# A change to a kernel

A Trainium2 kernel in raw Bass. Each change is traced through the code before it is run; then its result is given, and at the end why.

## The inputs

From the reference program:

~~~python
D_MODEL = 1024
BATCH = 1
SEQ = 256
DEPTH = 1
N_Q_HEADS = 8
N_KV_HEADS = 4
GQA_GROUP = N_Q_HEADS // N_KV_HEADS
HEAD_DIM = 128
WINDOW = 128
BLOCK = 128
N_HALO = -(-WINDOW // BLOCK)
NEG_INF = -1e30
CONV_CH = D_MODEL
CONV_WIDTH = 31
CONV_PAD = (CONV_WIDTH - 1) // 2
CONV_IN_W = 2 * CONV_CH
Q_W = N_Q_HEADS * HEAD_DIM
KV_W = N_KV_HEADS * HEAD_DIM
GATE_W = 2 * D_MODEL
Q_OFF = CONV_IN_W
K_OFF = Q_OFF + Q_W
V_OFF = K_OFF + KV_W
G_OFF = V_OFF + KV_W
IN_WIDTH = G_OFF + GATE_W
N_GROUPS = 4
EXPERTS_PER_GROUP = 8
N_EXPERTS = N_GROUPS * EXPERTS_PER_GROUP
TOP_K = 2
EXPERT_HIDDEN = D_MODEL // 4
LN_EPS = 1e-5
DEEPNORM_ALPHA = (2.0 * DEPTH) ** 0.25
DEEPNORM_BETA = (8.0 * DEPTH) ** -0.25
kernel_name = "hybrid_conv_swa_hmoe_encoder"
_drawn_inputs = setup_inputs
def setup_inputs(seed: int = 0) -> dict:
    key = jax.random.key(seed)
    ks = jax.random.split(key, 24)
    L, D = DEPTH, D_MODEL
    f32 = jnp.float32
    def nrm(k, shape, scale):
        return jax.random.normal(k, shape, f32) * scale
    x = nrm(ks[0], (BATCH, SEQ, D), 1.0)
    w_in = nrm(ks[1], (L, D, IN_WIDTH), D ** -0.5)
    w_in = w_in.at[:, :, V_OFF:V_OFF + KV_W].multiply(DEEPNORM_BETA)
    return {
        "x": x,
        "w_in": w_in,
        "b_gate": nrm(ks[2], (L, GATE_W), 0.02),
        "w_dw": nrm(ks[3], (L, CONV_WIDTH, CONV_CH), CONV_WIDTH ** -0.5),
        "b_dw": nrm(ks[4], (L, CONV_CH), 0.02),
        "conv_ln_g": 1.0 + nrm(ks[5], (L, CONV_CH), 0.02),
        "conv_ln_b": nrm(ks[6], (L, CONV_CH), 0.02),
        "w_conv_proj": nrm(ks[7], (L, CONV_CH, D), CONV_CH ** -0.5),
        "attn_sink": nrm(ks[8], (L, N_Q_HEADS), 0.5),
        "w_attn_proj": nrm(ks[9], (L, Q_W, D), Q_W ** -0.5),
        "w_out": nrm(ks[10], (L, D, D), D ** -0.5 * DEEPNORM_BETA),
        "ln1_g": 1.0 + nrm(ks[11], (L, D), 0.02),
        "ln1_b": nrm(ks[12], (L, D), 0.02),
        "w_router_group": nrm(ks[13], (L, D, N_GROUPS), D ** -0.5),
        "b_router_group": nrm(ks[14], (L, N_GROUPS), 0.01),
        "w_router_expert": nrm(ks[15], (L, D, N_EXPERTS), D ** -0.5),
        "b_router_expert": nrm(ks[16], (L, N_EXPERTS), 0.01),
        "w_gate_up": nrm(ks[17], (L, N_EXPERTS, D, 2 * EXPERT_HIDDEN), D ** -0.5),
        "w_down": nrm(ks[18], (L, N_EXPERTS, EXPERT_HIDDEN, D), EXPERT_HIDDEN ** -0.5 * DEEPNORM_BETA),
        "ln2_g": 1.0 + nrm(ks[19], (L, D), 0.02),
        "ln2_b": nrm(ks[20], (L, D), 0.02),
    }
def setup_inputs(seed=0):
    import zlib
    import numpy as np
    out = dict(_drawn_inputs(seed))
    spreads = {}
    factors = {'b_gate': 8.0,
     'b_dw': 7.782,
     'conv_ln_g': 8.0,
     'conv_ln_b': 8.0,
     'attn_sink': 42.046,
     'b_router_group': 5.963,
     'b_router_expert': 17.347,
     'ln2_g': 8.122,
     'ln2_b': 8.38}
    for name, (base, spread) in spreads.items():
        noise = np.random.default_rng([zlib.crc32(name.encode()), seed]).standard_normal(out[name].shape)
        drawn = base * np.exp(spread * noise) if base else spread * noise
        out[name] = __import__('jax').numpy.asarray(drawn.astype(out[name].dtype))
    for name, factor in factors.items():
        out[name] = (out[name] * factor).astype(out[name].dtype)
    return out
~~~

## The kernel

This version passes the check below. Parts that the changes do not touch are left out, as marked.

~~~python
from contextlib import ExitStack
import concourse.bass as bass
import numpy as np
from concourse import mybir
F32 = mybir.dt.float32
F32R = mybir.dt.float32r
I32 = mybir.dt.int32
ALU = mybir.AluOpType
ACT = mybir.ActivationFunctionType
X_AXIS = mybir.AxisListType.X
P = 128
D = 1024
SEQ = 256
HEADS, KV_HEADS = 8, 4
# ... lines 15 to 17 left out
GROUPS, PER_GROUP = 4, 8
EXPERTS = GROUPS * PER_GROUP
HIDDEN = D // 4
# ... lines 21 to 26 left out
KT = D // P
TT = SEQ // P
HT = HIDDEN // P
LOGITS = GROUPS + EXPERTS
HALF_ROWS = P // 2
NEEDLES = 8
HALF = 512
ORDER = [c for i in range(KT) for c in (i, KT + i)]
ORDER += list(range(16, 32)) + list(range(40, 48)) + list(range(32, 40))
N_IN = len(ORDER)
B_ATTN, B_CONV, B_OUT = N_IN, N_IN + KT, N_IN + 2 * KT
N_BLOCKS = N_IN + 3 * KT
Q_BLOCK, V_BLOCK, GATE_BLOCK = 16, 28, 32
WARM_START, WARM_ROUTE, WARM_PLACE = 3, 3, 1
RAW = 4
# ... lines 42 to 44 left out
def taps_in(b):
# ... lines 46 to 48 left out
        return 7
    if b < 34:
        return 0
# ... lines 52 to 57 stand in the diff
def splits_before(b):
    return b - sum(n < b for n in NATIVE)
WIN = 64
PAIRS = EXPERTS // 2
WINDOWS = SEQ // WIN
ROUTED = 2 * SEQ
SLOTS = 4
GU_N = KT * 2 * HIDDEN
# ... lines 66 to 84 stand in the diff
C_END = C_TOKEN + TT
A_BGATE = 0
A_WDW = 16
# ... lines 88 to 105 left out
def encoder_kernel(nc, xT, x, consts, dists, chan, rows, w_in, w_attn, w_conv, w_out, ln1, ln2, w_router,
                   w_gate_up, w_down, out):
    with ExitStack() as ctx:
        def sb(name, shape, dt=F32):
            return ctx.enter_context(nc.sbuf_tensor(name, shape, dt))
        def sem(name):
            return ctx.enter_context(nc.semaphore(name))
        slots = sb("slots", [P, SLOTS, SLOT_N])
        extra = sb("extra", [P, 2, GU_HALF])
# ... lines 115 to 118 left out
        raw = sb("raw", [P, RAW, D])
        gates = sb("gates", [P, 18, SEQ])
# ... lines 121 to 144 left out
        info_sb = sb("info", [P, 2, TT, 6], F32R)
# ... lines 146 to 158 left out
        qT = carve(HEADS * SEQ).rearrange("p (i t) -> p i t", i=HEADS)
        v_sb = carve(TT * KV_HEADS * P).rearrange("p (t n) -> p t n", t=TT)
        prob = carve(HEADS * TT * SEQ).rearrange("p (h t n) -> p h t n", h=HEADS, t=TT)
        dist = carve(TT * SEQ)
# ... lines 163 to 170 stand in the diff
        masked = rt[:, 1:3, :, :].rearrange("p a t e -> p (a t e)")[:, 0:TT * (EXPERTS + NEEDLES)].rearrange(
            "p (t n) -> p t n", t=TT)
        parts = [kT[:, 0, i * P:(i + 1) * P] for i in range(TT)]
# ... lines 174 to 182 left out
        spare_sb = nc.alloc_sbuf_tensor_at("spare", [P, 2, GU_HALF], F32, offset=a_at)
        late_sb = nc.alloc_sbuf_tensor_at("late", [P, 2, GU_HALF], F32, offset=x_at)
        weight_sb = nc.alloc_sbuf_tensor_at("weights", [P, 2, TT, EXPERTS], F32R, offset=sig_at + 4 * SEQ)
        sums_sb = nc.alloc_sbuf_tensor_at("sums", [P, 2, P], F32R, offset=kT_at + 4 * 2 * SEQ)
# ... lines 187 to 198 stand in the diff
        gat = [gat_sb[:, i, :, :] for i in range(2)]
        swished, h_sb = pT[:, 1, 0, :], pT[:, 1, 1, :]
        warm = pT[:, 0, 0, :]
        hT = kT[:, 0, :].rearrange("p (k n) -> p k n", k=HT)
        tri_r, ones_r, onehot = sums_sb[:, 0, :], sums_sb[:, 1, :], onehot_sb[:]
        info = [info_sb[:, i, :, :] for i in range(2)]
        info_parts = [info_sb[:, i, :, 1:5].rearrange("p t (j n) -> p t j n", n=2) for i in range(2)]
        weight_hi, weight_lo = weight_sb[:, 0, :, :], weight_sb[:, 1, :, :]
        token = [kT[:, 1, 32 + i:33 + i] for i in range(2)]
        weight = [kT[:, 1, 34 + i:35 + i] for i in range(2)]
        both_parts = kT[:, 1, 36:38]
# ... lines 210 to 214 left out
        bank = [ctx.enter_context(nc.psum_tensor(f"bank{i}", [P, HALF], F32)) for i in range(8)]
# ... lines 216 to 226 left out
        logit_bank = bank[7][:, 0:TT * LOGITS].rearrange("p (t n) -> p t n", t=TT)
        lg = bank[7][:, P:P + TT * LOGITS].rearrange("p (t n) -> p t n", t=TT)
        group_key = rg[:, 2, :, :]
        largest = bank[7][:, 224:224 + TT * NEEDLES].rearrange("p (t n) -> p t n", t=TT)
        first_place = bank[7][:, 240:240 + TT * 4].rearrange("p (t n) -> p t n", t=TT)
# ... lines 232 to 244 stand in the diff
        x_hi_done, x_lo_done = sem("x_hi_done"), sem("x_lo_done")
        w_hi_done, w_lo_done = sem("w_hi_done"), sem("w_lo_done")
        block_done = sem("block_done")
# ... lines 248 to 255 left out
        pv_done, o_hi_done, o_lo_done = sem("pv_done"), sem("o_hi_done"), sem("o_lo_done")
# ... lines 257 to 260 left out
        std_done, scaled, silu_done, c_lo_done = (sem(n) for n in ("std_done", "scaled", "silu_done", "c_lo_done"))
# ... lines 262 to 266 left out
        out_done, r_copied, z_done, x1_set = (sem(n) for n in ("out_done", "r_copied", "z_done", "x1_set"))
# ... lines 268 to 275 left out
        compact_built, gathered, xgT_even, xgT_odd, pads_set = (
            sem(n) for n in ("compact_built", "gathered", "xgT_even", "xgT_odd", "pads_set"))
        xg_ready, gat_built, info_done, info_copied, scatter_built = (
            sem(n) for n in ("xg_ready", "gat_built", "info_done", "info_copied", "scatter_built"))
        gu_half_done, gu_done, swish_done, h_ready, h_turned, hT_copied = (
            sem(n) for n in ("gu_half_done", "gu_done", "swish_done", "h_ready", "h_turned", "hT_copied"))
        down_done, y_hi_done, y_lo_done, scattered = (
            sem(n) for n in ("down_done", "y_hi_done", "y_lo_done", "scattered"))
# ... lines 284 to 287 left out
        def from_pair(p, n):
            return not isinstance(p, int) or p >= n
        def is_pair(p, n):
            return isinstance(p, int) and p == n
        def ln1_gain(k):
# ... lines 293 to 300 stand in the diff
            if b < B_CONV:
                return w_attn[b - B_ATTN]
            if b < B_OUT:
# ... lines 304 to 315 left out
                eng.wait_ge(conv_gated, q - B_CONV // 2 + 1)
        block = ctx.enter_context(nc.Block())
        @block.sync
# ... lines 319 to 330 stand in the diff
            for b in range(2, N_BLOCKS):
                if b >= RAW and b - RAW in NATIVE:
                    sp.wait_ge(block_done, b - RAW + 1)
                elif b >= RAW:
                    sp.wait_ge(w_lo_done, 2 * splits_before(b - RAW) + 2)
                sp.dma_start(raw[:, b % RAW, :], block_of(b)).then_inc(raw_loaded[b % RAW], 16)
                if b == 2:
                    sp.dma_start(par[:], chan).then_inc(s_par, 16)
                    sp.dma_start(con[:], consts).then_inc(s_con, 16)
                    sp.dma_start(dist, dists).then_inc(s_dist, 16)
                    sp.dma_start(row[:], rows.broadcast_to([P, R_END])).then_inc(s_row, 16)
                if b == 10:
                    load_gate_up(0)
# ... lines 344 to 384 stand in the diff
                with sp.Fori(0, EXPERTS) as e:
                    sp.wait_ge(scattered, e * 2 + PAIRS)
                    sp.dma_start(slots[:, 0, 0:GU_N], w_gate_up[e]).then_inc(more_loaded, 16)
                    sp.dma_start(slots[:, 0, GU_N:SLOT_N], w_down[e]).then_inc(more_loaded, 16)
            def store(t, c):
                n = slice(c * HALF, (c + 1) * HALF)
                sp.dma_start(out[t * P:(t + 1) * P, n], xt[:, t, n]).then_inc(s_out, 16)
            sp.wait_ge(result, 1)
            store(0, 1)
            sp.wait_ge(result, 2)
            store(1, 0)
            sp.wait_ge(result_by_pool, 1)
            store(0, 0)
            sp.wait_ge(result, 3)
            store(1, 1)
            sp.wait_ge(s_out, 16 * 2 * TT)
        @block.gpsimd
        def _(pool):
# ... lines 403 to 406 left out
            nc.gpsimd.memset(mean_ones[:], 1.0 / D).then_inc(consts_set, 1)
            nc.gpsimd.memset(eps[:], LN_EPS).then_inc(consts_set, 1)
            def split_lo(b):
                n = splits_before(b)
                for h in range(2):
                    m = slice(h * HALF, (h + 1) * HALF)
                    pool.wait_ge(w_hi_done, 2 * n + h + 1)
                    nc.gpsimd.tensor_tensor(w_lo[:, n % SPLIT, m], raw[:, b % RAW, m],
                                            w_hi[:, n % SPLIT, m].bitcast(F32), ALU.subtract).then_inc(w_lo_done, 1)
# ... lines 416 to 428 left out
            for t in range(TT):
                nc.gpsimd.tensor_tensor(xt[:, t, :], xt[:, t, :], ln_rows[:, 0, :], ALU.mult).then_inc(x1_set, 1)
# ... lines 431 to 437 stand in the diff
                    at = pool.value_load(starts[0:1, w[0], w[1]], min_val=0, max_val=ROUTED)
                    ins = nc.gpsimd.tensor_copy(xg[u][:, :, j * WIN:(j + 1) * WIN], xgT[:, :, bass.ds(at, WIN)])
                ins.then_inc(xg_ready, 1)
            pool.wait_ge(pads_set, 1)
            pool.wait_ge(xgT_even, KT // 2)
            pool.wait_ge(xgT_odd, KT // 2)
            with pool.Fori(1, PAIRS // 2) as i:
                for u in range(2):
                    pool.wait_ge(gu_done, i * 2 + (u - 1))
                    take_tokens(u, (0, bass.ds(i * 4 + 2 * u, 1)), (0, bass.ds(i * 4 + (2 * u + 1), 1)))
            load = pool.value_load(load_i[0:1, 0:1], min_val=0, max_val=SEQ)
            with pool.If(load > WIN):
                with pool.Fori(0, EXPERTS) as e:
                    for u in range(2):
                        pool.wait_ge(gu_done, e * 2 + (PAIRS + u - 1))
                        take_tokens(u, (1 + 2 * u, bass.ds(e, 1)), (2 + 2 * u, bass.ds(e, 1)))
            first_half = xt[:, 0, 0:HALF]
            pool.wait_ge(s_ln2, 16)
            pool.wait_ge(last_z, 1)
            nc.gpsimd.tensor_tensor(first_half, first_half, ln2_rows[:, 0, 0:HALF], ALU.mult).then_inc(scaled_z, 1)
            pool.wait_ge(scaled_z, 1)
            nc.gpsimd.tensor_tensor(first_half, first_half, ln2_rows[:, 1, 0:HALF], ALU.add).then_inc(result_by_pool, 1)
        @block.scalar
        def _(act):
            def split_hi(b):
                act.wait_ge(raw_loaded[b % RAW], 16 * (b // RAW + 1))
                n = splits_before(b)
                for h in range(2):
# ... lines 466 to 470 left out
                    nc.scalar.copy(w_hi[:, n % SPLIT, m], raw[:, b % RAW, m]).then_inc(w_hi_done, 1)
            def evacuate(q):
# ... lines 473 to 478 left out
                elif V_BLOCK // 2 <= q < GATE_BLOCK // 2:
                    act.wait_ge(block_done, GATE_BLOCK)
                    nc.scalar.copy(v_sb[:, q - V_BLOCK // 2, :], src[:]).then_inc(qkv_copied, 1)
                elif q < GATE_BLOCK // 2:
                    n = 2 * (q - Q_BLOCK // 2)
                    dst = qT[:, n:n + 2, :] if n < HEADS else kT[:, n - 8:n - 6, :]
                    nc.scalar.copy(dst, src[:].rearrange("p (a t) -> p a t", a=2)).then_inc(qkv_copied, 1)
# ... lines 486 to 494 left out
                elif q >= B_CONV // 2:
                    m = q - B_CONV // 2
                    act.wait_ge(merged, m + 1)
                    nc.scalar.copy(a_hi[:, 2 * m:2 * m + 2, :], gates[:, 2 * m:2 * m + 2, :]).then_inc(m_hi_done, 1)
# ... lines 499 to 509 left out
            def copy_pT(h):
                act.wait_ge(p_turned, h + 1)
                if h >= 2:
                    act.wait_ge(pv_done, h - 1)
                nc.scalar.copy(pT[:, h % 2, :, :], t_bank[:].rearrange("p (a t) -> p a t", a=2)).then_inc(p_copied, 1)
            def split_o(h):
                act.wait_ge(pv_done, h + 1)
                nc.scalar.copy(a_hi[:, h, :], o_bank[h % 2][:, 0:SEQ]).then_inc(o_hi_done, 1)
            def conv_silu(tiles):
                act.wait_ge(x_lo_done, 2)
                act.wait_ge(block_done, N_IN)
                for i in tiles:
# ... lines 522 to 524 left out
                    nc.scalar.activation(acc[:, i, :], acc[:, i, :], ACT.Silu, scale=g, bias=c).then_inc(silu_done, 1)
            for c in range(2):
                act.wait_ge(s_xT[c], 16)
                nc.scalar.copy(x_hi[:, 4 * c:4 * c + 4, :], xT_raw[:, 4 * c:4 * c + 4, :]).then_inc(x_hi_done, 1)
# ... lines 529 to 566 left out
            def copy_r(n, t, c):
                act.wait_ge(out_done, n + 1)
                nc.scalar.copy(xt[:, t, c * HALF:(c + 1) * HALF], out_bank[2 * t + c][:]).then_inc(r_copied, 1)
# ... lines 570 to 577 left out
            def split_x1(t, c):
                m = slice(c * HALF, (c + 1) * HALF)
                nc.scalar.copy(x1_hi[:, t, m], xt[:, t, m]).then_inc(x1_hi_done, 1)
# ... lines 581 to 595 left out
            for t in range(TT):
                nc.scalar.activation(rt[:, 7, t, :], masked[:, t, 0:EXPERTS], ACT.Exp, bias=rs[:, 2, t:t + 1])
            nc.scalar.activation(rg[:, 1, :, :], rg[:, 0, :, :], ACT.Exp).then_inc(router_exp, 1)
            def copy_info(p, u):
                act.wait_ge(info_done, p + 1)
# ... lines 601 to 617 stand in the diff
                    act.wait_ge(down_done, 2 * p)
                nc.scalar.copy(hT, turn_bank[:, 0:HT * P].rearrange("p (k n) -> p k n", k=HT)).then_inc(hT_copied, 1)
            def split_y_hi(p):
                for c in range(2):
                    act.wait_ge(down_done, 2 * p + (c + 1))
                    if c == 0 and from_pair(p, 1):
# ... lines 624 to 630 stand in the diff
                                         bias=ln1_shift(k)).then_inc(xgT_even, 1)
# ... lines 632 to 643 stand in the diff
                act.wait_ge(first_gathered, c + 1)
                for k in (2 * c, 2 * c + 1):
                    src = first_bank[c][:, (k % 2) * SEQ:(k % 2 + 1) * SEQ].rearrange("p (u n) -> p u n", u=2)
                    ins = nc.scalar.activation(first_xg[:, k, :, :], src, ACT.Identity, scale=ln1_gain(k),
                                               bias=ln1_shift(k))
# ... lines 649 to 661 stand in the diff
                    for u in range(2):
                        n = e * 2 + (PAIRS + u)
                        copy_info(n, u)
                        swish(n)
                        copy_hT(n)
# ... lines 667 to 673 left out
        def _(dve):
# ... lines 675 to 735 left out
            def scale():
                dve.wait_ge(std_done, 1)
                chained(nc.vector.reciprocal(rstd_bank[:, 0:SEQ], sig[:, 0, :]))
                for m in range(0, KT, 2):
                    nc.vector.tensor_tensor(acc[:, m:m + 2, :], acc[:, m:m + 2, :],
                                            rstd_bank[:, 0:SEQ].unsqueeze(1).broadcast_to([P, 2, SEQ]),
                                            ALU.mult).then_inc(scaled, 1)
            def evacuate(q):
                src = pair_bank[q % PSUM_PAIRS]
                if q < Q_BLOCK // 2:
                    dve.wait_ge(sigmoid_done, q + 1)
                    nc.vector.tensor_tensor(h_pad[:, q, PAD:PAD + SEQ], src[:, 0:SEQ], sig[:, q % 2, :],
                                            ALU.mult).then_inc(glu_done, 1)
                    dve.wait_ge(glu_done, q + 1)
                elif N_IN // 2 <= q < B_CONV // 2:
# ... lines 751 to 754 left out
                    nc.vector.tensor_tensor(g, src[:].rearrange("p (a t) -> p a t", a=2), g,
                                            ALU.mult).then_inc(attn_gated, 1)
                elif q >= B_CONV // 2:
# ... lines 758 to 760 left out
                    nc.vector.tensor_tensor(g, src[:].rearrange("p (a t) -> p a t", a=2), g,
                                            ALU.mult).then_inc(conv_gated, 1)
# ... lines 763 to 769 left out
            def take_scores(h):
                dve.wait_ge(scores_done, h + 1)
                slope = 2.0 ** (-8.0 * (h + 1) / HEADS)
                nc.vector.scalar_tensor_tensor(prob[:, h, :, :].rearrange("p t n -> p (t n)"), dist, -slope / SCALE,
                                               score_bank[h % 2][:], ALU.mult, ALU.add).then_inc(scores_read, 1)
                if h % 2:
# ... lines 776 to 780 left out
                    nc.vector.scalar_tensor_tensor(
# ... lines 782 to 784 left out
                        ALU.mult, ALU.min).then_inc(neg_max_done, 1)
            def sinks():
                dve.wait_ge(neg_max_done, HEADS // 2)
# ... lines 788 to 791 left out
            def denominators():
                dve.wait_ge(exp_done, HEADS)
# ... lines 794 to 805 left out
            for b in range(N_BLOCKS):
# ... lines 807 to 860 left out
                if b == B_SILU + 2:
                    for i in range(KT):
                        dve.wait_ge(silu_done, i + 1)
                        nc.vector.tensor_tensor(x_lo[:, i, :], acc[:, i, :], x_hi[:, i, :].bitcast(F32),
                                                ALU.subtract).then_inc(c_lo_done, 1)
                if b in (B_OUT - 5, B_OUT - 3):
# ... lines 867 to 870 left out
                    for c in range(2):
                        nc.vector.tensor_scalar(out_bank[2 * t + c][:], xt[:, t, c * HALF:(c + 1) * HALF], ALPHA, None,
                                                ALU.mult).then_inc(residual_set, 1)
# ... lines 874 to 881 left out
            def shift(t, done):
                nc.vector.tensor_scalar(mv[:, t, 4:5], mv[:, t, 0:1], mv[:, t, 3:4], -1.0, ALU.mult,
                                        ALU.mult).then_inc(done, 1)
# ... lines 885 to 929 left out
            nc.vector.tensor_scalar(onehot, marked[:, :, 0:EXPERTS], NEVER, None, ALU.is_equal).then_inc(onehot_done, 1)
# ... lines 931 to 939 left out
            for t in range(TT):
                nc.vector.tensor_tensor(
                    first_places[:, t, :].rearrange("p (j s) -> p j s", j=4),
                    iota[:, 0:WIN].unsqueeze(1).broadcast_to([P, 4, WIN]),
                    first_place[:, t, :].unsqueeze(2).broadcast_to([P, 4, WIN]), ALU.is_equal).then_inc(first_built, 1)
# ... lines 945 to 954 left out
            def build_gather(p, u):
                if from_pair(p, 2):
                    dve.wait_ge(info_done, p - 1)
                two = bass.ds(p * 2, 2)
                nc.vector.tensor_tensor(
                    gat[u].rearrange("p t (j s) -> p t j s", j=2),
                    iota[:, 0:WIN].unsqueeze(1).unsqueeze(1).broadcast_to([P, TT, 2, WIN]),
                    place[:, :, two].unsqueeze(3).broadcast_to([P, TT, 2, WIN]), ALU.is_equal)
                for n, part in enumerate((weight_hi, weight_lo)):
                    ins = nc.vector.tensor_copy(info_parts[u][:, :, :, n], part[:, :, two])
                ins.then_inc(gat_built, 1)
            def build_more(e, n, u):
# ... lines 967 to 974 left out
                for j in range(2):
                    ins = nc.vector.scalar_tensor_tensor(
                        gat[u][:, :, j * WIN:(j + 1) * WIN],
                        iota[:, 0:WIN].unsqueeze(1).broadcast_to([P, TT, WIN]), float(WIN * (1 + 2 * u + j)),
                        more_place[:, :, j:j + 1].broadcast_to([P, TT, WIN]), ALU.add, ALU.is_equal)
                ins.then_inc(gat_built, 1)
            def gate_times_up(p, u):
                dve.wait_ge(swish_done, p + 1)
# ... lines 983 to 989 stand in the diff
                    dve.wait_ge(scattered, p - 1)
                nc.vector.tensor_scalar(scatter_matrix[u], iota[:, 0:SEQ], token[u], None,
                                        ALU.is_equal).then_inc(scatter_built, 1)
            def split_y_lo(p):
                for c in range(2):
                    n = slice(c * HALF, (c + 1) * HALF)
                    dve.wait_ge(y_hi_done, 2 * p + (c + 1))
# ... lines 997 to 1003 stand in the diff
                                            ALU.mult, ALU.add).then_inc(xgT_odd, 1)
                    if k >= 4:
# ... lines 1006 to 1017 stand in the diff
            build_gather(1, 1)
            dve.wait_ge(ranks_done, 2)
            chained(nc.vector.tensor_copy(rt[:, 9, 0, :], bank[5][:, 0:EXPERTS]))
            chained(nc.vector.tensor_tensor_scan(rt[:, 9, 1, :], ones[:, 0:EXPERTS], rt[:, 9, 0, :], 0.0,
                                                 ALU.mult, ALU.add))
# ... lines 1023 to 1032 left out
            for t in range(TT):
                if t == 0:
                    chained(nc.vector.tensor_reduce(load_f[:], rt[0:1, 9, 0, :], X_AXIS, ALU.max))
                nc.vector.scalar_tensor_tensor(compact[:, t, :], iota, rs[:, 14, t:t + 1], first_choice[:, t, :],
                                               ALU.is_equal, ALU.add).then_inc(compact_built, 1)
            for w in range(WINDOWS + 1):
                nc.vector.tensor_scalar(starts_f[:, w, :], rt[0:1, 9, 1, :], float(WIN * w), float(ROUTED),
                                        ALU.add, ALU.min)
            chained(nc.vector.tensor_copy(load_i[:], load_f[:]))
# ... lines 1042 to 1053 stand in the diff
                    for u in range(2):
                        n = e * 2 + (PAIRS + u)
                        build_more(e, n, u)
                        gate_times_up(n, u)
                        build_scatter(n, u)
                        split_y_lo(n)
                dve.wait_ge(scattered, PAIRS + 2 * EXPERTS)
# ... lines 1061 to 1071 left out
            dve.wait_ge(scattered, PAIRS)
            moments(1, 1, out_bank[3][:])
            dve.wait_ge(s_ln2, 16)
# ... lines 1075 to 1081 left out
        def _(pe):
            mm = nc.tensor.matmul
# ... lines 1084 to 1088 left out
            def column_block(b, hi, lo, tile_ready=None):
# ... lines 1090 to 1096 left out
                for k in range(KT):
                    if b not in NATIVE and k % 4 == 0:
                        pe.wait_ge(w_lo_done, 2 * n + k // 4 + 1)
# ... lines 1100 to 1112 left out
            def value_block(b):
                n = splits_before(b)
                for a in range(2):
# ... lines 1116 to 1119 left out
                    pe.wait_ge(w_lo_done, 2 * n + a + 1)
# ... lines 1121 to 1147 left out
            def values(h):
                pe.wait_ge(p_copied, h + 1)
                if h == 0:
                    pe.wait_ge(qkv_copied, (GATE_BLOCK - Q_BLOCK) // 2)
                    pe.wait_ge(scores_read, HEADS)
# ... lines 1153 to 1157 left out
                ins.then_inc(pv_done, 1)
# ... lines 1159 to 1189 left out
            for b in range(B_ATTN, B_CONV):
# ... lines 1191 to 1194 left out
                if b == B_VAR + 3:
                    pe.wait_ge(p_copied, HEADS)
                    pe.wait_ge(wr_summed, 1)
                    mm(wr_bank[:, 0, :], mean_ones[:], wr_sums[:, 0, :], start=True, stop=True)
                    mm(wr_bank[:, 1, :], ones[:], wr_sums[:, 1, :], start=True, stop=True).then_inc(wr_means_done, 1)
# ... lines 1200 to 1206 left out
            for b in range(B_OUT, N_BLOCKS):
# ... lines 1208 to 1210 left out
                for c in range(2):
                    pe.wait_ge(w_lo_done, 2 * s + c + 1)
# ... lines 1213 to 1230 left out
            def logit_parts(t, c):
                for k in range(4 * c, 4 * c + 4):
                    rows_j = slice(k % 2 * HALF_ROWS, (k % 2 + 1) * HALF_ROWS)
# ... lines 1234 to 1265 left out
            mm(bank[5][:, 0:EXPERTS], ones_r, onehot[:, 1, :], start=False, stop=True).then_inc(ranks_done, 1)
            keep_warm(bank[2][:, 0:SEQ], WARM_PLACE, iota[:, 0:SEQ])
            def gather_first():
                for t in range(TT):
                    pe.wait_ge(x1_lo_done, 2 * t + 2)
                    pe.wait_ge(first_built, t + 1)
                    for k in range(KT):
                        n = slice(k * P, (k + 1) * P)
                        dst = first_bank[k // 2][:, (k % 2) * SEQ:(k % 2 + 1) * SEQ]
                        mm(dst, x1_hi[:, t, n], first_places[:, t, :], start=(t == 0 and k % 2 == 0), stop=False,
                           skip_group_check=True)
                        ins = mm(dst, x1_lo[:, t, n], first_places[:, t, :], start=False, stop=(t == TT - 1),
                                 skip_group_check=True)
                        if t == TT - 1 and k % 2:
# ... lines 1280 to 1285 stand in the diff
                    n = slice(k * P, (k + 1) * P)
                    for t in range(TT):
                        mm(out_bank[k % 4][:], x1_hi[:, t, n], compact[:, t, :], start=(t == 0), stop=False)
                        ins = mm(out_bank[k % 4][:], x1_lo[:, t, n], compact[:, t, :], start=False,
                                 stop=(t == TT - 1))
                    ins.then_inc(gathered, 1)
# ... lines 1292 to 1303 stand in the diff
                    if is_pair(p, 0) and k % 2 == 0:
# ... lines 1305 to 1340 stand in the diff
                    pe.wait_ge(scatter_built, p + 1)
                if is_pair(p, 0):
                    pe.wait_ge(sums_by_dve if c else sums_by_act, TT)
                pe.wait_ge(y_lo_done, 2 * p + (c + 1))
                for t in range(TT):
                    dst = out_bank[2 * t + c][:]
                    s = scatter_matrix[u][:, t * P:(t + 1) * P]
                    n = slice(c * HALF, (c + 1) * HALF)
                    mm(dst, s, y_hi[:, n], start=False, stop=False, skip_group_check=True)
                    ins = mm(dst, s, y_lo[:, n], start=False, stop=True, skip_group_check=True)
                    if c and t == TT - 1:
# ... lines 1352 to 1378 stand in the diff
            load = pe.value_load(load_i[0:1, 0:1], min_val=0, max_val=SEQ)
            with pe.If(load > WIN):
                with pe.Fori(0, EXPERTS) as e:
                    pe.wait_ge(more_loaded, e * 32 + 32)
                    for u in range(2):
                        n = e * 2 + (PAIRS + u)
# ... lines 1385 to 1391 stand in the diff
           ln1_g, ln1_b, w_router_group, b_router_group, w_router_expert, b_router_expert, w_gate_up, w_down,
           ln2_g, ln2_b):
# ... lines 1394 to 1438 left out
~~~

## The check

Each version is built for the chip and then run in the instruction-level simulator with its race detector on. The run must end, and the outputs must be finite and agree with the reference within bounds. A version can fail by a data race, a semaphore race, a deadlock, NaN or inf, wrong values, a read of memory that it has not written, or a refusal by the build. The simulator fills memory that was never written with NaN and refuses most reads of bytes that still belong to an earlier tile.

## Change 1, to the kernel above

~~~diff
--- before.py
+++ after.py
@@ -52,6 +52,7 @@
     return 4 if b == 34 else 10 if b < 39 else 8
 B_MEAN, B_VAR = 44, B_ATTN
 B_SILU = 53
+OVER_FREE = 61
 NATIVE = (0, 1)
 def split_block(n):
     return [b for b in range(N_BLOCKS) if b not in NATIVE][n]
@@ -66,19 +67,19 @@
 GU_HALF = GU_N // 2
 WD_N = HT * D
 SLOT_N = GU_N + WD_N
-SPARE, TOKENS, EXTRA = SLOTS, SLOTS + 1, SLOTS + 2
-HOMES = SLOTS + 3
-GU_HOME = [0, 1, 2, 3, EXTRA, SPARE]
-GU_HOME += [(0, 1, 2, 3, TOKENS, EXTRA, SPARE)[i % HOMES] for i in range(EXPERTS - len(GU_HOME))]
-FAR_AHEAD_TO = 8
-def load_number(e):
-    return GU_HOME[:e + 1].count(GU_HOME[e])
-def refilled_to(p):
-    if p < SLOTS // 2:
-        return 10
-    return min(EXPERTS, 2 * p + (7 if p < FAR_AHEAD_TO else 5))
-def last_tenant(e):
-    return max((n for n in range(e) if GU_HOME[n] == GU_HOME[e]), default=None)
+EXTRA, GU_HOMES = SLOTS, SLOTS + 2
+LATE, FIRST, WD_HOMES = SLOTS, SLOTS + 2, SLOTS + 4
+RING = 3
+def gu_home_of(e):
+    return (e % 2, 2 + e % 2, EXTRA + e % 2)[e // 2 % RING]
+def gu_loads(e):
+    return e // 2 // RING + 1
+def wd_home_of(e):
+    if e < 2:
+        return FIRST + e
+    return (LATE + e % 2, e % 2, 2 + e % 2)[e // 2 % RING]
+def wd_loads(e):
+    return 1 if e < 2 else (e // 2 + RING - 1) // RING
 C_IDENT, C_TRI, C_IOTA = 0, P, 2 * P
 C_RANK4 = C_IOTA + ROUTED
 C_TOKEN = C_RANK4 + GROUPS
@@ -163,8 +164,8 @@
         assert at[0] <= 2 * SLOT_N
         square = h_pad.rearrange("p i t -> p (i t)")[:, 0:KT * SEQ].rearrange("p (i t) -> p i t", i=KT)
         xT_raw = gates[:, 0:KT, :]
-        ln_rows = gates[:, 0:8, :].rearrange("p (a b) t -> p a (b t)", a=2)
-        ln2_rows = raw[:, 2:4, :]
+        ln_rows = raw[:, 2:4, :]
+        ln2_rows = slots[:, 2, 0:2 * D].rearrange("p (a n) -> p a n", a=2)
         rt_flat = rt[:].rearrange("p a t e -> p (a t e)")
         bias_wr = rt_flat[:, 0:KT * LOGITS].rearrange("p (k n) -> p k n", k=KT)
         wr_sums = rt_flat[:, KT * LOGITS:(KT + 2) * LOGITS].rearrange("p (a n) -> p a n", a=2)
@@ -187,12 +188,19 @@
         onehot_sb = nc.alloc_sbuf_tensor_at("onehot", [P, TT, EXPERTS], F32R, offset=kT_at + 4 * 3 * SEQ)
         gat_sb = nc.alloc_sbuf_tensor_at("gat", [P, 2, TT, P], F32R, offset=pT_at)
         def gu_home(e, c):
-            s = GU_HOME[e]
-            if s == SPARE:
-                return spare_sb[:, c, :]
-            if s == EXTRA:
-                return extra[:, c, :]
-            return late_sb[:, c, :] if s == TOKENS else slots[:, s, c * GU_HALF:(c + 1) * GU_HALF]
+            h = gu_home_of(e)
+            if h < SLOTS:
+                return slots[:, h, c * GU_HALF:(c + 1) * GU_HALF]
+            return (extra, spare_sb)[h - EXTRA][:, c, :]
+        def wd_home(e):
+            h = wd_home_of(e)
+            if h < SLOTS:
+                return slots[:, h, GU_N:SLOT_N]
+            if h < FIRST:
+                return late_sb[:, h - LATE, :]
+            return gates[:, (h - FIRST) * KT:(h - FIRST + 1) * KT, :].rearrange("p a t -> p (a t)")
+        def by_row(w):
+            return w.rearrange("p (k n) -> p k n", k=HT)
         scatter_matrix = [w_lo[:, 1, SEQ * i:SEQ * (i + 1)] for i in range(2)]
         xg = [raw[:, i, :].rearrange("p (k n) -> p k n", k=KT) for i in range(2)]
         first_xg = raw[:, 0:2, :].rearrange("p u (k n) -> p k u n", k=KT)
@@ -232,13 +240,13 @@
         marked = bank[7][:, 256:256 + TT * (EXPERTS + NEEDLES)].rearrange("p (t n) -> p t n", t=TT)
         wr_bank = bank[5][:, 0:2 * LOGITS].rearrange("p (a n) -> p a n", a=2)
         turned_bank = [bank[0], bank[1], bank[2], bank[0]]
-        gu_bank, y_bank, turn_bank = bank[0], [bank[1], bank[2]], bank[7]
+        y_bank, turn_bank = [bank[1], bank[2]], bank[7]
         s_xT = [sem(f"s_xT{c}") for c in range(2)]
         s_con, s_par, s_row, s_xt = (sem(n) for n in ("s_con", "s_par", "s_row", "s_xt"))
         s_ln1, s_ln2, s_wr, s_out = (sem(n) for n in ("s_ln1", "s_ln2", "s_wr", "s_out"))
         raw_loaded = [sem(f"raw_loaded{i}") for i in range(RAW)]
-        gu_loaded = [[sem(f"gu_loaded{i}_{c}") for c in range(2)] for i in range(HOMES)]
-        wd_loaded = [sem(f"wd_loaded{i}") for i in range(SLOTS)]
+        gu_loaded = [[sem(f"gu_loaded{i}_{c}") for c in range(2)] for i in range(GU_HOMES)]
+        wd_loaded = [sem(f"wd_loaded{i}") for i in range(WD_HOMES)]
         consts_set, warm_set = sem("consts_set"), sem("warm_set")
         residual_set, sums_by_act, sums_by_dve = (sem(n) for n in ("residual_set", "sums_by_act", "sums_by_dve"))
         written = sem("written")
@@ -293,8 +301,12 @@
             return par[:, A_LN1 + k:A_LN1 + k + 1]
         def ln1_shift(k):
             return par[:, A_LN1 + KT + k:A_LN1 + KT + k + 1]
-        def info_bank(p):
-            return turn_bank if is_pair(p, 0) else gu_bank
+        def info_out(p):
+            if is_pair(p, 0) or is_pair(p, 1):
+                return turn_bank[:, 8 * p:8 * p + 6]
+            return bank[0][:, 0:6]
+        def gu_bank(p):
+            return bank[6] if is_pair(p, 1) else bank[0]
         def block_of(b):
             if b < B_ATTN:
                 return w_in[ORDER[b]]
@@ -319,12 +331,12 @@
         def _(sp):
             def load_half(e, c):
                 n = slice(c * GU_HALF, (c + 1) * GU_HALF)
-                sp.dma_start(gu_home(e, c), w_gate_up[e, :, n]).then_inc(gu_loaded[GU_HOME[e]][c], 16)
+                sp.dma_start(gu_home(e, c), w_gate_up[e, :, n]).then_inc(gu_loaded[gu_home_of(e)][c], 16)
             def load_gate_up(e):
                 for c in range(2):
                     load_half(e, c)
             def load_down(e):
-                sp.dma_start(slots[:, e % SLOTS, GU_N:SLOT_N], w_down[e]).then_inc(wd_loaded[e % SLOTS], 16)
+                sp.dma_start(wd_home(e), w_down[e]).then_inc(wd_loaded[wd_home_of(e)], 16)
             for c in range(2):
                 sp.dma_start(xT_raw[:, 4 * c:4 * c + 4, :], xT[:, 4 * c:4 * c + 4, :]).then_inc(s_xT[c], 16)
                 sp.dma_start(raw[:, c, :], block_of(c)).then_inc(raw_loaded[c], 16)
@@ -344,41 +356,47 @@
                 if b == 14:
                     load_gate_up(1)
                 if b == 18:
-                    load_down(0)
-                    load_down(1)
+                    load_down(2)
+                    load_down(3)
                 if b == 22:
                     sp.dma_start(xt[:], x.rearrange("(t p) n -> p t n", p=P)).then_inc(s_xt, 16)
                     sp.dma_start(wr, w_router).then_inc(s_wr, 16)
                 if b == 26:
                     load_gate_up(4)
+                if b == OVER_FREE:
+                    sp.wait_ge(silu_done, KT)
+                    sp.wait_ge(c_lo_done, KT)
+                    sp.wait_ge(pv_done, HEADS)
+                if OVER_FREE <= b < OVER_FREE + 8 and (b - OVER_FREE) % 2 == 0:
+                    load_half(2 + (b - OVER_FREE) // 4, (b - OVER_FREE) // 2 % 2)
+                if b == OVER_FREE + 8 or b == OVER_FREE + 10:
+                    load_down(4 + (b - OVER_FREE - 8) // 2)
             sp.wait_ge(m_lo_done, KT // 2)
+            load_down(0)
+            load_down(1)
+            sp.wait_ge(w_lo_done, 2 * splits_before(N_BLOCKS))
             sp.dma_start(ln_rows, ln1.broadcast_to([P, 2, D])).then_inc(s_ln1, 16)
-            sp.wait_ge(silu_done, KT)
-            sp.wait_ge(pv_done, HEADS)
-            for e in (2, 3):
-                load_gate_up(e)
-            for e in (2, 3):
-                load_down(e)
-            sp.wait_ge(w_lo_done, 2 * splits_before(N_BLOCKS))
-            sp.dma_start(ln2_rows, ln2.broadcast_to([P, 2, D])).then_inc(s_ln2, 16)
             sp.wait_ge(out_done, 2 * TT)
             load_gate_up(5)
-            def refill(experts):
+            def refill(p):
                 for c in range(2):
-                    for e in experts:
-                        if last_tenant(e) is None:
-                            sp.wait_ge(gathered, KT)
-                        else:
-                            sp.wait_ge(gu_done if c else gu_half_done, last_tenant(e) // 2 + 1)
+                    sp.wait_ge(gu_done if c else gu_half_done, p - RING + 1)
+                    for e in (2 * p, 2 * p + 1):
                         load_half(e, c)
-            refill((6, 7))
-            for p in range(SLOTS // 2, PAIRS):
-                sp.wait_ge(down_done, 2 * (p - 1))
+            def refill_down(p):
+                sp.wait_ge(down_done, 2 * (p - RING + 1))
                 for e in (2 * p, 2 * p + 1):
                     load_down(e)
-                if p == SLOTS // 2:
-                    refill((8, 9))
-                refill(range(refilled_to(p - 1), refilled_to(p)))
+            refill(RING)
+            refill(RING + 1)
+            sp.wait_ge(gathered, KT)
+            refill_down(RING)
+            refill_down(RING + 1)
+            for p in range(RING + 2, PAIRS):
+                refill(p)
+                refill_down(p)
+            sp.wait_ge(gu_done, PAIRS - 2)
+            sp.dma_start(ln2_rows, ln2.broadcast_to([P, 2, D])).then_inc(s_ln2, 16)
             sp.wait_ge(load_known, 1)
             load = sp.value_load(load_i[0:1, 0:1], min_val=0, max_val=SEQ)
             with sp.If(load > WIN):
@@ -431,7 +449,7 @@
             for t in range(TT):
                 pool.wait_ge(x1_set, t + 1)
                 nc.gpsimd.tensor_tensor(xt[:, t, :], xt[:, t, :], ln_rows[:, 1, :], ALU.add).then_inc(x1_set, 1)
-            pool.wait_ge(x1_set, 2 * TT)
+            pool.wait_ge(down_done, 2)
             nc.gpsimd.memset(xgT[:, :, ROUTED:], 0.0).then_inc(pads_set, 1)
             def take_tokens(u, first, second):
                 for j, w in enumerate((first, second)):
@@ -601,17 +619,17 @@
                 if from_pair(p, 2):
                     act.wait_ge(h_ready, p - 1)
                     act.wait_ge(scatter_built, p - 1)
-                nc.scalar.copy(token[u], info_bank(p)[:, 0:1])
+                nc.scalar.copy(token[u], info_out(p)[:, 0:1])
                 for j in range(2):
                     rows_j = slice(j * WIN, (j + 1) * WIN)
-                    ins = nc.scalar.activation(both_parts[rows_j, :], info_bank(p)[rows_j, 1 + 2 * j:3 + 2 * j], ACT.Copy,
+                    ins = nc.scalar.activation(both_parts[rows_j, :], info_out(p)[rows_j, 1 + 2 * j:3 + 2 * j], ACT.Copy,
                                                accum_out=weight[u][rows_j, :])
                 ins.then_inc(info_copied, 1)
             def swish(p):
                 act.wait_ge(gu_done, p + 1)
                 if from_pair(p, 1):
                     act.wait_ge(h_ready, p)
-                nc.scalar.activation(swished, gu_bank[:, 0:HIDDEN], ACT.Silu).then_inc(swish_done, 1)
+                nc.scalar.activation(swished, gu_bank(p)[:, 0:HIDDEN], ACT.Silu).then_inc(swish_done, 1)
             def copy_hT(p):
                 act.wait_ge(h_turned, p + 1)
                 if from_pair(p, 1):
@@ -624,7 +642,8 @@
                         act.wait_ge(scattered, p)
                     nc.scalar.copy(y_hi[:, c * HALF:(c + 1) * HALF], y_bank[c][:]).then_inc(y_hi_done, 1)
             def copy_sorted():
-                act.wait_ge(pads_set, 1)
+                act.wait_ge(down_done, 2)
+                act.wait_ge(x1_set, 2 * TT)
                 for k in range(0, KT, 2):
                     act.wait_ge(gathered, k + 1)
                     nc.scalar.activation(xgT[:, k, 0:ROUTED], out_bank[k % 4][:], ACT.Identity, scale=ln1_gain(k),
@@ -632,12 +651,10 @@
                     if k >= 4:
                         act.wait_ge(xgT_even, k // 2 + 1)
                         nc.scalar.mul(out_bank[k % 4][:], xt[:, k % 4 // 2, 0:HALF], ALPHA).then_inc(sums_by_act, 1)
-            def pair(p, u, last=False):
+            def pair(p, u):
                 swish(p)
-                if is_pair(p, 1):
-                    copy_sorted()
                 copy_hT(p)
-                if not last:
+                if p < PAIRS - 1:
                     copy_info(p + 1, 1 - u)
                 split_y_hi(p)
             for c in range(4):
@@ -649,13 +666,17 @@
                 ins.then_inc(first_copied, 1)
             nc.scalar.activation(sig[:, 0, 0:1], eps[:, 0:1], ACT.Silu)
             copy_info(0, 0)
-            for p in range(2):
-                pair(p, p)
-            with act.Fori(1, PAIRS // 2 - 1) as i:
-                for u in range(2):
-                    pair(i * 2 + u, u)
-            for p in range(PAIRS - 2, PAIRS):
-                pair(p, p % 2, last=(p == PAIRS - 1))
+            copy_info(1, 1)
+            swish(0)
+            copy_hT(0)
+            swish(1)
+            split_y_hi(0)
+            copy_sorted()
+            copy_hT(1)
+            copy_info(2, 0)
+            split_y_hi(1)
+            for p in range(2, PAIRS):
+                pair(p, p % 2)
             load = act.value_load(load_i[0:1, 0:1], min_val=0, max_val=SEQ)
             with act.If(load > WIN):
                 with act.Fori(0, EXPERTS) as e:
@@ -983,7 +1004,7 @@
                 dve.wait_ge(info_copied, p + 1)
                 if from_pair(p, 1):
                     dve.wait_ge(h_turned, p)
-                nc.vector.scalar_tensor_tensor(h_sb, swished, weight[u], gu_bank[:, HIDDEN:], ALU.mult,
+                nc.vector.scalar_tensor_tensor(h_sb, swished, weight[u], gu_bank(p)[:, HIDDEN:], ALU.mult,
                                                ALU.mult).then_inc(h_ready, 1)
             def build_scatter(p, u):
                 if from_pair(p, 2):
@@ -997,7 +1018,8 @@
                     nc.vector.tensor_tensor(y_lo[:, n], y_bank[c][:], y_hi[:, n].bitcast(F32),
                                             ALU.subtract).then_inc(y_lo_done, 1)
             def copy_sorted():
-                dve.wait_ge(pads_set, 1)
+                dve.wait_ge(down_done, 2)
+                dve.wait_ge(x1_set, 2 * TT)
                 for k in range(1, KT, 2):
                     dve.wait_ge(gathered, k + 1)
                     nc.vector.tensor_scalar(xgT[:, k, 0:ROUTED], out_bank[k % 4][:], ln1_gain(k), ln1_shift(k),
@@ -1006,12 +1028,10 @@
                         dve.wait_ge(xgT_odd, k // 2 + 1)
                         nc.vector.tensor_scalar(out_bank[k % 4][:], xt[:, k % 4 // 2, HALF:], ALPHA, None,
                                                 ALU.mult).then_inc(sums_by_dve, 1)
-            def pair(p, u, build=True):
+            def pair(p, u):
                 gate_times_up(p, u)
-                if is_pair(p, 1):
-                    copy_sorted()
                 build_scatter(p, u)
-                if build:
+                if p + 2 < PAIRS:
                     build_gather(p + 2, u)
                 split_y_lo(p)
             build_gather(0, 0)
@@ -1042,12 +1062,14 @@
             nc.vector.tensor_copy(starts[:], starts_f).then_inc(load_known, 1)
             dve.wait_ge(load_known, 1)
             for p in range(2):
-                pair(p, p)
-            with dve.Fori(1, PAIRS // 2 - 1) as i:
-                for u in range(2):
-                    pair(i * 2 + u, u)
-            for p in range(PAIRS - 2, PAIRS):
-                pair(p, p % 2, build=False)
+                gate_times_up(p, p)
+                build_scatter(p, p)
+                build_gather(p + 2, p)
+            split_y_lo(0)
+            copy_sorted()
+            split_y_lo(1)
+            for p in range(2, PAIRS):
+                pair(p, p % 2)
             load = dve.value_load(load_i[0:1, 0:1], min_val=0, max_val=SEQ)
             with dve.If(load > WIN):
                 with dve.Fori(0, EXPERTS) as e:
@@ -1280,6 +1302,7 @@
                             ins.then_inc(first_gathered, 1)
             def gather_sorted():
                 pe.wait_ge(compact_built, TT)
+                pe.wait_ge(h_ready, 2)
                 for k in range(KT):
                     if k >= 4:
                         pe.wait_ge(xgT_odd if k % 2 else xgT_even, (k - 4) // 2 + 1)
@@ -1292,12 +1315,12 @@
             def slot_info(p, u):
                 pe.wait_ge(gat_built, p + 1)
                 for t in range(TT):
-                    ins = mm(info_bank(p)[:, 0:6], gat[u][:, t, :], info[u][:, t, :], start=(t == 0), stop=(t == TT - 1))
+                    ins = mm(info_out(p), gat[u][:, t, :], info[u][:, t, :], start=(t == 0), stop=(t == TT - 1))
                 ins.then_inc(info_done, 1)
             def products(p, u, weights):
                 if from_pair(p, 2):
                     pe.wait_ge(xg_ready, p - 1)
-                if from_pair(p, 1):
+                if from_pair(p, 2):
                     pe.wait_ge(h_ready, p)
                     pe.wait_ge(info_copied, p + 1)
                 for k in range(KT):
@@ -1305,36 +1328,38 @@
                         pe.wait_ge(first_copied, k // 2 + 1)
                     n = slice(k % (KT // 2) * 2 * HIDDEN, (k % (KT // 2) + 1) * 2 * HIDDEN)
                     for j in range(2):
-                        ins = mm(gu_bank[j * WIN:(j + 1) * WIN, :], xg[u][:, k, j * WIN:(j + 1) * WIN],
+                        ins = mm(gu_bank(p)[j * WIN:(j + 1) * WIN, :], xg[u][:, k, j * WIN:(j + 1) * WIN],
                                  weights(j, k // (KT // 2), k % (KT // 2) == 0)[:, n], start=(k == 0), stop=(k == KT - 1))
                     if k == KT // 2 - 1:
                         ins.then_inc(gu_half_done, 1)
+                        if is_pair(p, 1):
+                            turn_h(0)
                 ins.then_inc(gu_done, 1)
             def gate_up(p, u):
                 def weights(j, c, first):
                     e = 2 * p + j
                     if first:
-                        pe.wait_ge(gu_loaded[GU_HOME[e]][c], 16 * load_number(e))
+                        pe.wait_ge(gu_loaded[gu_home_of(e)][c], 16 * gu_loads(e))
                     return gu_home(e, c)
                 products(p, u, weights)
             def gate_up_more(n, u):
                 products(n, u, lambda j, c, first: slots[:, 0, c * GU_HALF:(c + 1) * GU_HALF])
             def turn_h(p):
                 pe.wait_ge(h_ready, p + 1)
-                pe.wait_ge(info_copied, p + 1)
+                pe.wait_ge(info_copied, 2 if is_pair(p, 0) else p + 1)
                 for k in range(HT):
                     ins = nc.tensor.transpose(turn_bank[:, k * P:(k + 1) * P], h_sb[:, k * P:(k + 1) * P], ident)
                 ins.then_inc(h_turned, 1)
-            def down(p, slot):
-                pe.wait_ge(hT_copied, p + 1)
-                if from_pair(p, 1):
-                    pe.wait_ge(y_lo_done, 2 * p)
+            def down(p, weights):
                 for c in range(2):
+                    pe.wait_ge(hT_copied, p + 1)
+                    if from_pair(p, 1):
+                        pe.wait_ge(y_lo_done, 2 * p - 1 + c)
+                    n = slice(c * HALF, (c + 1) * HALF)
                     for k in range(HT):
                         for j in range(2):
-                            w = slots[:, slot[j], GU_N:SLOT_N].rearrange("p (k n) -> p k n", k=HT)
                             ins = mm(y_bank[c][j * WIN:(j + 1) * WIN, :], hT[:, k, j * WIN:(j + 1) * WIN],
-                                     w[:, k, c * HALF:(c + 1) * HALF], start=(k == 0), stop=(k == HT - 1))
+                                     by_row(weights(j))[:, k, n], start=(k == 0), stop=(k == HT - 1))
                     ins.then_inc(down_done, 1)
             def scatter(p, u, c):
                 if c == 0:
@@ -1352,27 +1377,34 @@
                         ins.then_inc(scattered, 1)
                     elif is_pair(p, PAIRS - 1):
                         ins.then_inc(last_done, 1)
+            def down_pair(p):
+                for e in (2 * p, 2 * p + 1):
+                    pe.wait_ge(wd_loaded[wd_home_of(e)], 16 * wd_loads(e))
+                down(p, lambda j: wd_home(2 * p + j))
             def pair(p):
                 u = p % 2
-                if p >= 1:
-                    gate_up(p, u)
-                    if p == 1:
-                        gather_sorted()
-                        pe.wait_ge(xgT_odd, KT // 2)
-                        pe.wait_ge(xgT_even, KT // 2)
-                    scatter(p - 1, 1 - u, 0)
+                gate_up(p, u)
+                scatter(p - 1, 1 - u, 0)
                 turn_h(p)
-                if p >= 1:
-                    scatter(p - 1, 1 - u, 1)
+                scatter(p - 1, 1 - u, 1)
                 if p < PAIRS - 1:
                     slot_info(p + 1, 1 - u)
-                for e in (2 * p, 2 * p + 1):
-                    pe.wait_ge(wd_loaded[e % SLOTS], 16 * (e // SLOTS + 1))
-                down(p, (2 * u, 2 * u + 1))
+                down_pair(p)
             gather_first()
             slot_info(0, 0)
+            slot_info(1, 1)
             gate_up(0, 0)
-            for p in range(PAIRS):
+            gate_up(1, 1)
+            down_pair(0)
+            gather_sorted()
+            turn_h(1)
+            slot_info(2, 0)
+            down_pair(1)
+            pe.wait_ge(xgT_odd, KT // 2)
+            pe.wait_ge(xgT_even, KT // 2)
+            for c in range(2):
+                scatter(0, 0, c)
+            for p in range(2, PAIRS):
                 pair(p)
             for c in range(2):
                 scatter(PAIRS - 1, 1, c)
@@ -1385,7 +1417,7 @@
                         slot_info(n, u)
                         gate_up_more(n, u)
                         turn_h(n)
-                        down(n, (0, 0))
+                        down(n, lambda j: slots[:, 0, GU_N:SLOT_N])
                         for c in range(2):
                             scatter(n, u, c)
 def kernel(x, w_in, b_gate, w_dw, b_dw, conv_ln_g, conv_ln_b, w_conv_proj, attn_sink, w_attn_proj, w_out,
~~~

### Trace

1. Hunks, in order.
- Constants: `OVER_FREE = 61`. The homes become a ring of three pairs: gate-up in slots 0/1, slots 2/3, extra/spare; down in gates (experts 0, 1 only), slots 0/1, slots 2/3, late.
- Views: `ln_rows` moves to `raw[:, 2:4, :]`, `ln2_rows` to `slots[:, 2, 0:2*D]`. New `wd_home`, `by_row`.
- Banks: `info_out` puts pairs 0 and 1 in bank 7, columns 0:6 and 8:14. `gu_bank(1)` is bank 6, otherwise bank 0. Semaphore lists are resized.
- SP: early loads at b = 61 to 71, `refill`, `refill_down`, ln2 at the end.
- Pool: the pad memset waits `down_done`.
- ACT, DVE: copies use the new banks, `copy_sorted` moves, the pair loops are unrolled.
- PE: pair 1's gate-up is hoisted, `turn_h(0)` sits inside it, `down` waits per bank, and there is a new prologue.

2. Home arithmetic. Experts 0,1 use slots 0,1; 2,3 use slots 2,3; 4 uses extra, 5 spare; 6,7 use slots 0,1 again with `gu_loads` = 6//2//3+1 = 2. For down, 2,3 take slots 0,1; 4,5 slots 2,3; 6,7 late; 8,9 slots 0,1. `wd_loads` gives 1, 1, (3+2)//3 = 1, (4+2)//3 = 2, and expert 12 (late again) gives 8//3 = 2. Each agrees with the loads issued. Shapes: `WD_N` = 2048 = `GU_HALF` = 8*256, so late and gates views both fit.

3. Can the loads at b = 61 overwrite live attention or conv data? The carved area (at most `2 * SLOT_N`) includes qT, v_sb, prob and dist. `pv_done` at HEADS follows the reads of v_sb, and scores and transposes precede it. The conv side is covered by `silu_done` and `c_lo_done`, the latter being the DVE read of `acc`. The carve list's first lines are left out, so any further tenant is unseen. Could these waits hang SP? Raw block 61 is already issued; the DVE step for `c_lo_done` is at `B_SILU + 2` = 55, before conv projection blocks 56 onward. Nothing printed makes it need block 62. Experts 4 and 5's down loads come at 69 and 71, both inside `range(2, 72)`.

4. Row tenants. `ln_rows` is loaded after `w_lo_done` reaches its final count, so the last raw blocks are consumed; xg uses `raw[:, 0:2]`, which is disjoint. For `ln2_rows`, slot 2's gate-up tenants are pairs 1, 4, 7, 10, 13. `gu_done` at 14 covers pair 13. Pairs 14 and 15 use extra/spare and slots 0/1, and the overflow loop uses slot 0. Closed by `sp.wait_ge(gu_done, PAIRS - 2)`.

5. Do gates hold something when `load_down(0)` lands? `m_lo_done` at KT//2 follows the last merged read. The gates tensor has 18*256 = 4608 columns, exactly 8*(512+64), the size xgT needs; its definition is left out, but the moved waits fit that alias. If so, xgT writes must follow pair 0's down reads. The memset and both `copy_sorted` carry a wait on `down_done` 2, incremented by the last down matmul of each half. The lost ordering on xt is restored by `wait_ge(x1_set, 2 * TT)`. Pads and sorted columns are disjoint, and `take_tokens` still waits for all three semaphores.

6. Refills. `refill(3)` waits `gu_half_done` 1, then `gu_done` 1: pair 0's halves in slots 0/1. `refill(4)` waits for 2: pair 1. `refill_down(3)` needs late, which aliases x1; `sp.wait_ge(gathered, KT)` precedes it. `refill_down(4)` waits `down_done` 4, which is pair 1, tenant of slots 0/1. Middle trip p = 8 waits gate-up 6 and down 12, which is pair 5, same residue. Last p = 15 waits 13 and 26, pair 12. Pair p-1's weights are always issued before the waits for p, so SP and PE do not wait in a ring.

7. Prologue by hand. PE: info 0, info 1, gate-up 0, first half of gate-up 1, `turn_h(0)`, second half, down 0, gather, `turn_h(1)`, info 2, down 1, scatter 0. ACT: info 0, info 1, swish 0, hT 0, swish 1, y_hi 0, sorted, hT 1, info 2, y_hi 1. DVE: product 0, scatter build 0, gather build 2, product 1, scatter build 1, gather build 3, y_lo 0, sorted, y_lo 1. `turn_h(0)` needs `h_ready` 1, which needs swish 0 and `info_copied` 1; both are earlier. Product 1 needs `h_turned` 1 and swish 2, which follow gate-up 1. Gather waits `h_ready` 2. Its k = 4 needs `xgT_even` 1, from ACT after y_hi 0, which needs only down 0. y_hi 1 waits `scattered` 1; PE reaches scatter 0 after down 1, which needs hT 1, earlier on ACT. No cycle.

8. Bank 6 for pair 1: could `gather_sorted` overwrite it early? `pe.wait_ge(h_ready, 2)` follows DVE's read, and ACT's swish precedes that. Its earlier contents, if a first gather bank, are released by `first_copied` up to 4, waited in gate-up 0. Later gather matmuls rewrite full banks, so bits for the accumulating scatter are set. `turn_h(0)` inside an open group writes bank 7, so its zero region misses bank 6.

9. Bank 7: `slot_info(1, 1)` waits only `gat_built` 2, and `build_gather(1, 1)` waits for nothing. Can PE write columns 8:14 while `copy_info(0, 0)` reads columns 0:6? The Trainium skill's PSUM page says an engine pair collides by bank and quadrant, not by address. No printed wait separates them. The bytes are disjoint, and the second `start` clears bits only, so values survive. By schedule, PE issues both tiny groups immediately after the first gather, with both gathers built back to back on DVE. ACT still has gather copies and a Silu before `copy_info(0, 0)`. An overlap is thus unlikely in a timed run, though not excluded by order. The later overwrite is guarded by `info_copied` 2 in `turn_h(0)`.

10. `down` per bank: c = 0 waits `y_lo_done` 2p-1, the release of bank 1 by pair p-1; c = 1 waits 2p for bank 2. Pair 1 waits 1 and 2, pair 15 waits 29 and 30, and the overflow loop uses the same expression. hT is safe because `copy_hT` waits `down_done` 2p.

11. Steady pair 2: products wait `xg_ready` 1, `h_ready` 2, `info_copied` 3; `slot_info(3)` writes bank 0 after `turn_h(2)`. `copy_info(3)` waits `h_ready` 2 and `scatter_built` 2, satisfied. Pair 15 builds and copies no further info, on all three engines.

12. Weighing: an open point is step 9's bank-7 neighbourhood, possible as a bank conflict but disjoint in bytes and apart in the likely schedule. The riskiest new storage, down weights in gates under xgT, is closed by the `down_done` 2 waits. The forecast is a pass, with a data race as the main alternative.

Verdict before the run: it passes the check (chance of passing: 62 in 100).

### Result

The version failed with a data race.

~~~text
PsumBankConflict: PSUM bank conflict (core 0): Activation READ(bank7) and the earlier PE WRITE(bank7) both use PSUM bank 7, partitions 0-31, and nothing orders them: the earlier instruction is PE instruction #1707 and engine Activation is only synchronized with PE instructions through #1705.
Prior Instruction I-5024 :  PE Matmult out=[dt.float32@bank7_set+8:[[512, 128], [1, 6]]] in=[dt.float32r@info_set+18:[[24, 128], [1, 6]], dt.float32r@gat_56_set+384:[[512, 128], [1, 128]]] start_tensor_calc=False stop_tensor_calc=True tile_size=(128, 128) tile_position=(0, 0)  update:S[info_done]++1
Current Instruction I-1524 : ACT TensorCopy wait:S[info_done]>=1 out=[dt.float32@kT_set+288:[[1024, 128], [1, 1]]] in=[dt.float32@bank7_set:[[512, 128], [1, 1]]] 
~~~

## Trying a fix

Step 9 found it: the message's PE write at `bank7_set+8` is `slot_info(1, 1)`, and ACT's read is `copy_info(0, 0)`, waiting only for `info_done` 1. The repair must start that read after both groups; the copies' adjacent `both_parts` writes need ordering too.

~~~diff
--- before.py
+++ after.py
@@ -616,5 +616,7 @@
             nc.scalar.activation(rg[:, 1, :, :], rg[:, 0, :, :], ACT.Exp).then_inc(router_exp, 1)
             def copy_info(p, u):
-                act.wait_ge(info_done, p + 1)
+                act.wait_ge(info_done, 2 if is_pair(p, 0) else p + 1)
+                if is_pair(p, 1):
+                    act.wait_ge(info_copied, 1)
                 if from_pair(p, 2):
                     act.wait_ge(h_ready, p - 1)
~~~

Count 2 of `info_done` puts both bank 7 groups before either copy, and `turn_h(0)` waits `info_copied` 2 before PE writes there again. `slot_info(1, 1)` needs only `gat_built` 2, so no cycle appears. The wait for `info_copied` 1 names an increment already issued by ACT and orders the two `both_parts` writes. The remaining risk is a second fault in storage whose lines are left out, such as the early loads at `OVER_FREE` or bank 6. Chance of passing: 74 in 100.

The patched version passed the check.

The run confirms that the two waits together let the kernel pass the check; it was not run on a chip. The wait for `info_done` 2 cures the fault, and pair 1 keeps its place in bank 7. It gives up the overlap of pair 0's info copy with pair 1's info matmuls. The try's word "must" is too strong: a PE wait for `info_copied` 1 before `slot_info(1, 1)` would also order the two accesses, though that was not run. No run tested the `info_copied` 1 wait alone.

## Why change 1 failed

The PSUM page's rule of bank and quadrant decides. Before the change `info_bank` put pair 1 in bank 0, and PE's next write of bank 7 was `turn_h(0)`, behind `info_copied`.

On a chip the page reports `PSUM_COLLISION` and mostly wrong read data when a TensorE write and a ScalarE read overlap there, disjoint columns included. Whether the two overlap in time on a chip is not run; the hazard is real.

The trace in hindsight. Step 9 went wrong in its closing. It found the pair, cited the bank-and-quadrant rule and wrote "No printed wait separates them", then called an overlap "unlikely in a timed run" and treated that as enough. The check's race detector looks for a missing order, so the likely schedule decides nothing. Its remark that bytes are disjoint and values survive had no bearing either, by the page it cited.

The printed waits settled it beforehand: `copy_info` waited for `info_done` of p + 1, `slot_info` waits for `gat_built`, and PE first waits for `info_copied` 2 in `turn_h(0)`, after both writes. The patched version raises the first of these to 2 for pair 0.

Step 12 repeated the error by ranking a certain missing order as a mere alternative to a pass. The ring counts in steps 2, 6 and 10 recount correctly. Step 6's sentence that pair p-1's weights are "always issued before the waits for p" is false for p = 4: `refill(RING + 1)` waits before `refill_down(RING)` issues pair 3's down weights. That wait needs only pair 1, so no ring forms. Step 7 likewise misplaces `h_turned` 1, which comes between the halves of gate-up 1 and does not follow it.

To carry over. When a change packs two small matmul outputs into different columns of one PSUM bank, on partitions that share a quadrant, check that a wait orders the second write against the other engine's read of the first. An unlikely overlap or disjoint columns does not supply that order.
